# A change to a kernel

A Trainium2 kernel in raw Bass. Each change is traced through the code before it is run; then its result is given, and at the end why.

## The inputs

From the reference program:

~~~python
D_MODEL = 1024
BATCH = 1
SEQ = 1024
DEPTH = 1
BRANCH_WIDTH = D_MODEL // 2
N_BRANCHES = 3
GM_CHUNK = 128
GM_GROUPS = 8
GM_GROUP_DIM = BRANCH_WIDTH // GM_GROUPS
DN_HEADS = 4
DN_HEAD_DIM = BRANCH_WIDTH // DN_HEADS
DN_CHUNK = 64
CONV_WIDTH = 4
SB_HEADS = 8
SB_HEAD_DIM = BRANCH_WIDTH // SB_HEADS
SB_BLOCK = 128
D_FF = 4 * D_MODEL
NORM_EPS = 1e-6
PROJ_SIZES = (BRANCH_WIDTH, BRANCH_WIDTH, BRANCH_WIDTH, BRANCH_WIDTH, BRANCH_WIDTH, BRANCH_WIDTH, DN_HEADS, DN_HEADS, BRANCH_WIDTH, BRANCH_WIDTH, BRANCH_WIDTH, N_BRANCHES * D_MODEL)
P_IN = 9 * BRANCH_WIDTH + 2 * DN_HEADS + N_BRANCHES * D_MODEL
kernel_name = "hybrid_gated_gmlp_deltanet_stickbreaking"
_drawn_inputs = setup_inputs
def setup_inputs(seed: int = 0) -> dict:
    key = jax.random.key(seed)
    ks = jax.random.split(key, 16)
    f32 = jnp.float32
    nrm = lambda k, shp: jax.random.normal(k, shp, f32)
    x = nrm(ks[0], (BATCH, SEQ, D_MODEL))
    norm_g = 1.0 + 0.05 * nrm(ks[1], (DEPTH, 4, D_MODEL))
    w_in = nrm(ks[2], (DEPTH, D_MODEL, P_IN)) * D_MODEL ** -0.5
    b_in = 0.01 * nrm(ks[3], (DEPTH, P_IN))
    sgu_ln_g = 1.0 + 0.05 * nrm(ks[4], (DEPTH, BRANCH_WIDTH))
    sgu_ln_b = 0.01 * nrm(ks[5], (DEPTH, BRANCH_WIDTH))
    w_spatial = nrm(ks[6], (DEPTH, GM_GROUPS, GM_CHUNK, GM_CHUNK)) * GM_CHUNK ** -0.5
    b_spatial = 1.0 + 0.05 * nrm(ks[7], (DEPTH, GM_GROUPS, GM_CHUNK))
    conv_w = nrm(ks[8], (DEPTH, CONV_WIDTH, 3 * BRANCH_WIDTH)) * CONV_WIDTH ** -0.5
    a_log = jnp.log(jax.random.uniform(ks[9], (DEPTH, DN_HEADS), f32, 1.0, 16.0))
    dt = jnp.exp(jax.random.uniform(ks[10], (DEPTH, DN_HEADS), f32, float(np.log(1e-3)), float(np.log(1e-1))))
    dt_bias = dt + jnp.log(-jnp.expm1(-dt))
    dn_norm_g = 1.0 + 0.05 * nrm(ks[11], (DEPTH, DN_HEAD_DIM))
    w_branch = nrm(ks[12], (DEPTH, N_BRANCHES, BRANCH_WIDTH, D_MODEL)) * BRANCH_WIDTH ** -0.5
    w_out = nrm(ks[13], (DEPTH, D_MODEL, D_MODEL)) * D_MODEL ** -0.5
    w_ff1 = nrm(ks[14], (DEPTH, D_MODEL, D_FF)) * D_MODEL ** -0.5
    w_ff2 = nrm(ks[15], (DEPTH, D_FF, D_MODEL)) * D_FF ** -0.5
    return {"x": x, "norm_g": norm_g, "w_in": w_in, "b_in": b_in,
            "sgu_ln_g": sgu_ln_g, "sgu_ln_b": sgu_ln_b, "w_spatial": w_spatial, "b_spatial": b_spatial,
            "conv_w": conv_w, "a_log": a_log, "dt_bias": dt_bias, "dn_norm_g": dn_norm_g,
            "w_branch": w_branch, "w_out": w_out, "w_ff1": w_ff1, "w_ff2": w_ff2}
def setup_inputs(seed=0):
    import zlib
    import numpy as np
    out = dict(_drawn_inputs(seed))
    spreads = {}
    factors = {'b_in': 4.605, 'sgu_ln_g': 4.056, 'sgu_ln_b': 8.0, 'b_spatial': 2.834, 'dn_norm_g': 2.815}
    for name, (base, spread) in spreads.items():
        noise = np.random.default_rng([zlib.crc32(name.encode()), seed]).standard_normal(out[name].shape)
        drawn = base * np.exp(spread * noise) if base else spread * noise
        out[name] = jnp.asarray(drawn.astype(out[name].dtype))
    for name, factor in factors.items():
        out[name] = (out[name] * factor).astype(out[name].dtype)
    return out
~~~

## The kernel

This version passes the check below. Parts that the changes do not touch are left out, as marked.

~~~python
import concourse.bass as bass
from concourse import mybir
from contextlib import ExitStack
import numpy as np
P = 128
D = 1024
S = 1024
KT = D // P
HALF = 512
BW = 512
EPS = 1e-6
NCH = S // P
# ... lines 13 to 21 left out
N_ST = 12
# ... lines 23 to 45 left out
def hybrid_decoder_layer(nc, xT, w_stream, w_bd, w_spT, cols_in, consts_in, outT):
# ... lines 47 to 53 left out
    fT = nc.dram_tensor("hidden", (KT, P, S), f32, kind="Internal").ap()
    qT = nc.dram_tensor("hidden_quarters", (7, 16, P, HALF), f32, kind="Internal").ap()
# ... lines 56 to 62 left out
    with top:
# ... lines 64 to 266 left out
        f_sqr, f_hr, f_lr = sem("f_sqr"), sem("f_hr"), sem("f_lr")
        e_sq, e_added, e_total, e_ln, e_root = (sem(n) for n in ("e_sq", "e_added", "e_total", "e_ln", "e_root"))
        st_mm, st_hi, st_lo, st_sum, st_copy, st_add, st_f = z_ready, b_ready, keep_ready, p_ready, turned, av_done, a_ready
        MM0, HI0, LO0, SUM0, COPY0, ADD0, F0 = 96, 96, 96, 96, 96, 1 + 48, 96
        t_scl, t_sum, t_hi, t_lo = dn_scan_mm, dn_scan_ev, g_turned, g_bias
        TSCL0, TSUM0, THI0, TLO0 = 64, 60, 8, 8
        f_st, FST0 = [at_loaded, vT_loaded], (128, 64)
        q_st, Q0 = dn_b, 24
        h_sum, HSUM0 = g_scaled, 4
        r_ld, RLD0 = [dn_loaded, dn_z, dn_rows, gu_load], (192, 64, 128, 32)
        w_ld, WLD0 = [raw_loaded[0], yc_ld[0], raw_loaded[1], yc_ld[1]], (16 * 64, 16, 16 * 64, 16)
        old_ld, old_st, OLD0, old_sum, OLDSUM0 = yc_ld[2], yc_ld[3], 16, masks_set, 7
# ... lines 279 to 404 left out
        class Beside:
            def __init__(self, n0, weights, funcs):
                self.n0, self.funcs, self.slot, self.at, self.sum = n0, funcs, 0, 0, 0.0
                self.weights, self.total, self.split = weights, 32 * len(funcs), 0
            def steps(self):
# ... lines 410 to 412 left out
                out = range(self.at, end)
                self.at = end
# ... lines 415 to 432 left out
        def dve_beside(dve, b, lag=0):
            b.steps()
            end = b.at if b.at == b.total else b.at - lag
            while 16 * b.split + 16 <= end:
# ... lines 437 to 488 left out
        for m in range(N_ST):
            SEQ += ([(m + 1, 1)] if m + 1 < N_ST else []) + [(m, 4), (m, 3)]
            SEQ += [(m + 1, p) for p in (2, 6, 5, 7)] if m + 1 < N_ST else []
# ... lines 492 to 506 left out
        QP = {1: 0, 2: 1, 3: 2, 4: 3, 5: 4, 6: 5, 7: 6}
# ... lines 508 to 520 left out
        SUM_OF = {c: SUM0 + 4 * N_ST + 1 + sum(x[0] in (5, 6, 7, 3) for x in CH[:c]) for c in range(N_CH) if CH[c][0] in (5, 6, 7, 3)}
        PHASES = (1, 2, 5, 6, 7, 4, 3)
        U0 = {p: 16 * i for i, p in enumerate(PHASES)}
        LAST_USE = {2: -1, 5: 12, 6: 28, 7: 56, 4: 60, 3: 76}
        HALVES, LOADED, NEEDS = {}, {}, {}
        at, users, counts = 0, [None] * 4, list(WLD0)
        for c, (p, np_, kq) in enumerate(CH):
            wide = 2 if p in (5, 7, 3) else 1
            at += at % 2 if wide == 2 else 0
            HALVES[c] = [(at + j) % 4 for j in range(wide)]
# ... lines 531 to 537 left out
            at += wide
# ... lines 539 to 554 left out
        def cell(p, kq, lower):
# ... lines 556 to 558 left out
            return a[:, 4 * (kq % 2):4 * (kq % 2) + 4, half_of(kq // 2)]
# ... lines 560 to 563 left out
        FRONT = {(N_ST - 1, 2): [0, 1], (N_ST - 1, 6): [2, 3, 4, 5], (N_ST - 1, 7): [6, 7], (N_ST - 1, 4): [8]}
        PREP = {0: [9], 1: [10, 11, 12], 2: [13, 14, 15]}
# ... lines 566 to 574 left out
        LO_SLOT = {u: c for c, us in PREP.items() for u in us}
        def ring(u):
            h = 2 + u % 2 if u >= 96 else u % 4
            at = f_t[h][:] if h < 2 else mixed_half(7, h - 2) if u < 16 else sum_x1[:, HALF * (h - 2):HALF * (h - 2) + HALF]
            n = RLD0[h] + 16 * (u // 4 + 1 if u < 96 else 24 + (u - 96) // 2 + 1)
            return at, h, n
        def ring_before(u):
            return u - (2 if u >= 96 else 4)
# ... lines 583 to 590 left out
        def half_of(hf):
            return slice(HALF * hf, HALF * hf + HALF)
        def half_pass(n0):
            return [(b, n0 + b // 2, b % 2) for b in range(8)]
        def half_product(pe, n, s, hf, a_hi, a_lo, fills, ready=None):
            pe.wait_ge(lo_ready[s], n + 1)
            pe.wait_ge(bank_read[s], 1 + fills)
            t = half_of(hf)
# ... lines 599 to 605 left out
        def total_of(pe, hf, squares, added, total):
            pe.wait_ge(*added)
            nc.tensor.matmul(d_bank[hf][:], ones[:], squares[:, half_of(hf)], start=True, stop=True).then_inc(total, 1)
        def inverse_norm(act, hf, out, total, ln, root):
            act.wait_ge(total, hf + 1)
            nc.scalar.activation(out[:, half_of(hf)], d_bank[hf][:], ACT.Ln, scale=1.0 / D, bias=eps).then_inc(ln, 1)
            act.wait_ge(ln, hf + 1)
            nc.scalar.activation(out[:, half_of(hf)], out[:, half_of(hf)], ACT.Exp, scale=-0.5).then_inc(root, 1)
        block = top.enter_context(nc.Block())
        @block.sync
        def _(sp):
# ... lines 617 to 632 left out
            for one in (*stored, dn_yst, *dn_taken, *y_stored, at_read, av_done, ml_ready, f_lr):
# ... lines 634 to 663 left out
            def store_y(i, T):
                sp.wait_ge(av_read, 2 + 8 * i + (4 if T else 8))
                sp.dma_start(yT[8 + i, :, half_of(T)], a_y[:, half_of(T)]).then_inc(y_stored[T], 16)
# ... lines 667 to 766 left out
            def load_x(r):
                hf, q = divmod(r, 4)
                t = half_of(hf)
                sp.dma_start(x_fin[:, 2 * q:2 * q + 2, t], xT[2 * q:2 * q + 2, :, t].rearrange("k p s -> p k s")).then_inc(x_ld[r], 16)
            def load_x1(r):
                hf, q = divmod(r, 4)
                t = half_of(hf)
# ... lines 774 to 782 left out
            def store_hidden(e, row, hf):
                sp.wait_ge(f_sqr, e + 1)
                sp.dma_start(fT[row, :, half_of(hf)], f_t[e % 2][:]).then_inc(f_st[e % 2], 16)
# ... lines 786 to 797 left out
            def store_event(m, c):
                sp.wait_ge(f_sqr, 16 + 4 * m + EVENTS[c])
                sp.dma_start(qT[QP[QUARTERS[c]], 4 + m], place(m, c)).then_inc(q_st[m % 2], 16)
            def store_sum(m, c):
                sp.wait_ge(h_sum, HSUM0 + 4 * m + SUMS[c])
                sp.dma_start(qT[QP[QUARTERS[c]], 4 + m], place(m, c)).then_inc(q_st[m % 2], 16)
            def load_old(t):
                if t:
                    sp.wait_ge(old_st, OLD0 + 64 * t)
                else:
                    for v in range(2):
                        sp.wait_ge(f_st[v], FST0[v] + 16 * 8)
                    sp.wait_ge(t_lo, TLO0 + 16)
                for h, (row, hf) in enumerate(((t, 0), (t, 1), (4 + t, 0), (4 + t, 1))):
                    sp.dma_start(ring(h)[0], fT[row, :, half_of(hf)]).then_inc(old_ld, 16)
            def store_old(t):
                sp.wait_ge(old_sum, OLDSUM0 + 4 * t + 4)
                for h, p in enumerate((5, 7, 4, 6)):
                    sp.dma_start(qT[QP[p], t], ring(h)[0]).then_inc(old_st, 16)
            def load_quarter(u):
                p, j = PHASES[u // 16], u % 16
                at, h, n = ring(u)
                if u < 4:
                    sp.wait_ge(old_st, OLD0 + 64 * 4)
                else:
                    if u in (18, 19):
                        sp.wait_ge(st_f, F0 + 4 * N_ST)
                    sp.wait_ge(f_lr, 1 + ring_before(u) + 1)
                if u in (14, 15):
                    sp.wait_ge(q_st[u % 2], Q0 + 16 * (42 if u == 14 else 38))
                if u == 47:
                    sp.wait_ge(q_st[1], Q0 + 16 * 42)
                source = qT[QP[p], j] if j >= 4 or p in (5, 6, 7, 4) else fT[j if p == 1 else 4 + j, :, half_of(1 if p == 3 else 0)]
                sp.dma_start(at, source).then_inc(r_ld[h], 16)
            def load_raw(c):
                p, np_, kq = CH[c]
                if c < 4:
                    sp.wait_ge(lo_ready[1], PAIR_ST + N_ST)
                    sp.wait_ge(st_sum, SUM0 + 4 * N_ST)
                    sp.wait_ge(lo_ready[0], PAIR_ST + N_ST)
                for x in NEEDS[c]:
                    sp.wait_ge(*((st_sum, SUM_OF[x]) if x in SUM_OF else (c_low, CUP0 + x + 1)))
                w = [w_stream[44 + 8 * kq + np_, s] for s in range(2)]
                k1, k2 = slice(0, HALF), slice(HALF, 2 * HALF)
                if p == 5:
                    sp.dma_start(w_raw[HALVES[c][0] // 2][:], w[1]).then_inc(w_ld[HALVES[c][0]], 16)
                    return
                one = w[0][:, k1] if p in (1, 6, 7) else w[0][:, k2] if p in (2, 3) else w[1][:, k2]
                sp.dma_start(raw_half(HALVES[c][0]), one).then_inc(w_ld[HALVES[c][0]], 16)
                if p == 7:
                    sp.dma_start(raw_half(HALVES[c][1]), w[1][:, k1]).then_inc(w_ld[HALVES[c][1]], 16)
                if p == 3:
                    if (np_, kq) == (0, 0):
                        for v in range(2):
                            sp.wait_ge(f_st[v], FST0[v] + 16 * (8 + 8))
                    sp.dma_start(raw_half(HALVES[c][1]), sT[4 * np_ + kq]).then_inc(w_ld[HALVES[c][1]], 16)
            late = []
            for i in range(len(SEQ) + 2):
                now, late = late, []
                m, p = SEQ[i - 1] if 0 < i <= len(SEQ) else (0, 0)
                if p in EVENT_AT and p != 3:
                    late.append((m, EVENT_AT[p]))
                for one in now:
                    store_event(*one)
                if i == 2:
                    for s in range(2):
                        load_st(1, s)
                if p in (4, 3) and m + 2 < N_ST:
                    load_st(m + 2, 0 if p == 4 else 1)
                if p == 4 and 1 <= m < N_ST - 1:
                    for c in ("t1", "t3", "t2"):
                        store_sum(m - 1, c)
                if p == 3 and 1 <= m < N_ST - 1:
                    store_sum(m - 1, "t4")
                if p == 7 and m % 2 == 1 and m <= 7:
                    load_old((m - 1) // 2)
                if p == 5 and m % 2 == 1 and 3 <= m <= 9:
                    store_old((m - 3) // 2)
                if (m, p) == (N_ST - 2, 3):
                    for c in range(4):
                        load_raw(c)
                    for u in range(4):
                        load_quarter(u)
                if (m, p) == (N_ST - 1, 6):
                    load_quarter(4)
                    load_quarter(5)
                if (m, p) == (N_ST - 1, 5):
                    for u in range(6, 10):
                        load_quarter(u)
                if (m, p) == (N_ST - 1, 7):
                    for c in ("t1", "t3", "t2", "t4"):
                        store_sum(m - 1, c)
# ... lines 890 to 896 stand in the diff
                sp.dma_start(x_end[:, 2 * q:2 * q + 2, t], x1T[2 * q:2 * q + 2, :, t].rearrange("k p s -> p k s")).then_inc(x1_back[r], 16)
            for c in range(-1, N_CH):
# ... lines 899 to 907 stand in the diff
                if x in SUM_OF and CH[x][0] == 6:
                    sp.wait_ge(st_sum, SUM_OF[x])
                    sp.dma_start(sT[4 * CH[x][1] + CH[x][2]], temp(x)).then_inc(f_st[CH[x][2] % 2], 16)
                if c == 96:
                    sp.wait_ge(st_mm, MM0 + 84 + 96)
                    for hf in range(2):
                        sp.wait_ge(x1_st[hf], 16 * KT)
                    for r in range(8):
                        load_x1(r)
            for hf in range(2):
                for k in range(KT):
                    sp.wait_ge(out_ready, KT * hf + k + 1)
                    sp.dma_start(outT[k, :, half_of(hf)], mixed[:, k, half_of(hf)]).then_inc(out_st, 16)
            sp.wait_ge(out_st, 16 * 2 * KT)
        @block.scalar
        def _(act):
            exp_ln_tables()
            act.wait_ge(g_loaded, 16)
            def root0(hf):
                t = slice(HALF * hf, HALF * hf + HALF)
                act.wait_ge(x_ss, hf + 1)
                nc.scalar.activation(rstd0[:, t], d_bank[hf][:], ACT.Ln, scale=1.0 / D, bias=eps).then_inc(x_ln, 1)
                act.wait_ge(x_ln, hf + 1)
                nc.scalar.activation(rstd0[:, t], rstd0[:, t], ACT.Exp, scale=-0.5).then_inc(x_root, 1)
            for hf in range(2):
                t = slice(HALF * hf, HALF * hf + HALF)
                for k in range(KT):
                    if hf == 0 and k in (0, 2, 3):
                        first_hi(act, max(0, k - 2), 1 if k else 0)
                    if (hf, k) == (0, 0):
                        act.wait_ge(x_first, 16)
                    else:
                        act.wait_ge(x_in[4 * hf + k // 2], 16)
                    nc.scalar.activation(pre_hi[:, k, t], x_sb[:, k, t], ACT.Copy, scale=cols[:, V_NORM + k:V_NORM + k + 1]).then_inc(x_hi, 1)
                    if k == 0:
                        nc.scalar.activation(sum0[:, t], x_sb[:, k, t], ACT.Square).then_inc(x_sq, 1)
                    else:
                        c = 7 * hf + k - 1
                        if c >= 2:
                            act.wait_ge(x_sum, c - 1)
                        nc.scalar.activation(sq0[c % 2][:], x_sb[:, k, t], ACT.Square).then_inc(x_sq, 1)
                    if (hf, k) == (0, 0):
                        first_hi(act, 1, 0)
                    if hf and k in (4, 5):
                        split_hi(act, 1, k - 4, free=True)
            act.wait_ge(ones_set, 2)
            root0(0)
            root0(1)
            act.wait_ge(loaded, 32)
            nc.scalar.activation(wbd_parts[:], ident[:, None, :].broadcast_to([P, KT, P]), ACT.Copy, scale=0.0).then_inc(wbd_zero, 1)
            act.wait_ge(wbd_zero, 1)
            nc.scalar.activation(wbd_parts[:, :, 0:8], wbd[:], ACT.Copy).then_inc(small, 1)
            def normal_upper(k):
                act.wait_ge(ht_ready, k + 1)
                nc.scalar.activation(act_hi[:, k, :], h_t[k % 2][:], ACT.Copy).then_inc(ht_hi, 1)
            for hf in range(2):
                for s in range(2):
                    finish_projection(act, 0, s, hf)
            for n in range(1, N_PRE):
                for s in range(2):
                    for hf in range(2):
                        finish_projection(act, n, s, hf)
                        if hf:
                            split_hi(act, n + 1, s)
                        if n < 3:
                            normal_upper(4 * (n - 1) + 2 * s + hf)
            with act.Fori(N_PRE, N_SB - 1) as i:
                for s in range(2):
                    act_block(act, i, s, ACT.Identity)
            act.wait_ge(small, 3)
            nc.scalar.activation(bd_beta[:], bd[:, :, 0:4].rearrange("p n h -> p h n"), ACT.Sigmoid).then_inc(small, 1)
            act.wait_ge(small, 6)
            nc.scalar.activation(bt[2][:], bt[1][:], ACT.Exp).then_inc(small, 1)
            act.wait_ge(small, 7)
            nc.scalar.activation(bt[2][:], bt[2][:], ACT.Ln, bias=1.0).then_inc(small, 1)
            for h in range(4):
                last = nc.scalar.activation(bt[3][:, h, :], cols[:, V_ALOG + h:V_ALOG + h + 1].broadcast_to([P, NCH]), ACT.Exp)
            last.then_inc(small, 1)
            act_block(act, N_SB - 1, 0, ACT.Identity)
            act.wait_ge(small, 12)
# ... lines 988 to 1141 left out
                            gate_sigmoid(act, 12 * i + 2 * q + dd, hf)
                        if (i, q) == (0, 1):
                            if r == 0:
                                for v in range(2):
                                    act.wait_ge(stored[v], 1 + 16 * PAIR_BR)
                            split_yc_hi(act, r)
                    split_hi(act, n + 1, s)
                    if q % 3 == 2:
                        for dd in range(2):
                            d = 4 * i + 2 * (q // 3) + dd
                            act.wait_ge(m_added, 16 * i + 8 * (q // 3) + 6 + 2 * dd)
                            settle(act)
                            nc.scalar.activation(tile_of(act_hi, d), m_acc[:, dd, :], ACT.Copy).then_inc(mh_ready, 1)
            exp_ln_tables()
            def take_x1(hf, k):
                t = half_of(hf)
                c = KT * hf + k
                act.wait_ge(x1_ready, c + 1)
                if c >= 2:
                    act.wait_ge(c_added, 1 + c - 1)
                nc.scalar.activation(c_sq[c % 2][:, 0:HALF], mixed[:, k, t], ACT.Square).then_inc(c_squared, 1)
                nc.scalar.activation(act_hi[:, k, t], mixed[:, k, t], ACT.Copy, scale=cols[:, V_NORM + 16 + k:V_NORM + 17 + k]).then_inc(c_hi, 1)
                act.dma_start(x1T[k, :, t], mixed[:, k, t]).then_inc(x1_st[hf], 16)
            for hf in range(2):
                t = half_of(hf)
                for b, n, s in half_pass(PAIR_OUT + 4 * hf):
                    fill = FILLS_OUT + n - PAIR_OUT
                    act.wait_ge(blk_done[s], n + 1)
                    nc.scalar.activation(mixed[:, b, t], g_bank[s][:], ACT.Copy).then_inc(bank_read[s], 1)
                    split_hi(act, n + 1, s)
                    act.wait_ge(bank_read[s], 1 + fill + 1)
                    if 8 * hf + b >= 2:
                        act.wait_ge(o_added, 1 + 8 * hf + b - 1)
                    nc.scalar.activation(n_sq[s][:], mixed[:, b, t], ACT.Square).then_inc(o_sq, 1)
                    if hf:
                        if b == 0:
                            inverse_norm(act, 0, root_out, o_total, o_ln, o_root)
                        for k in TILES_AT[b]:
                            take_x1(0, k)
            def square_hidden(e):
                act.wait_ge(bank_read[e % 2], 1 + FILLS_OUT + PAIR_FF - PAIR_OUT + e // 2 + 1)
                nc.scalar.activation(f_t[e % 2][:], f_t[e % 2][:], ACT.Square).then_inc(f_sqr, 1)
            def square_event(m, c):
                act.wait_ge(st_f, F0 + 4 * m + EVENTS[c])
                nc.scalar.activation(place(m, c), place(m, c), ACT.Square).then_inc(f_sqr, 1)
            def scaled_x1(k):
                nc.scalar.activation(mixed[:, k, :], mixed[:, k, :], ACT.Copy, scale=cols[:, V_NORM + 16 + k:V_NORM + 17 + k]).then_inc(t_scl, 1)
            def sum_upper(kk, p):
                act.wait_ge(t_sum, TSUM0 + 4 * kk + 4)
                k, t = (kk, half_of(0)) if p == 5 else (kk, half_of(1)) if p == 7 else (kk + 4, half_of(0)) if p == 4 else (kk + 4, half_of(1))
                nc.scalar.activation(quarter(p, 0)[:, kk, :], mixed[:, k, t], ACT.Copy).then_inc(t_hi, 1)
            def later_upper(m, p):
                act.wait_ge(st_sum, SUM0 + 4 * m + {5: 1, 7: 2, 6: 3, 3: 4}[p])
                if m:
                    act.wait_ge(st_mm, MM[m - 1, p])
                elif p == 5:
                    act.wait_ge(blk_done[1], PAIR_ST)
                hi, lo, k = W_OF[p]
                nc.scalar.activation(hi[:, k:k + 4, :], s_t[{5: 0, 7: 1, 6: 2, 3: 0}[p]][:, 0:HALF].rearrange("p (k c) -> p k c", c=P), ACT.Copy).then_inc(st_hi, 1)
            def fourth_upper(m):
                act.wait_ge(raw_loaded[1], 16 * (PAIR_ST + m) + 16)
                act.wait_ge(*((st_mm, MM[m - 1, 4]) if m else (blk_done[1], PAIR_ST)))
                nc.scalar.activation(w_hi[1][:, 4:8, :], w_raw[1][:, HALF:2 * HALF].rearrange("p (k c) -> p k c", c=P), ACT.Copy).then_inc(hi_ready[1], 1)
            def first_upper(m):
                act.wait_ge(raw_loaded[0], 16 * (PAIR_ST + m) + 16)
                act.wait_ge(*((st_mm, MM[m - 1, 2]) if m else (blk_done[0], PAIR_ST)))
                nc.scalar.activation(w_hi[0][:], w_raw[0][:].rearrange("p (k c) -> p k c", k=KT), ACT.Copy).then_inc(hi_ready[0], 1)
            def copy_product(m, p):
                act.wait_ge(st_mm, MM[m, p])
                if m:
                    act.wait_ge(st_add, ADD0 + 3 * (m - 1) + ADDS[{1: "11", 6: "12", 7: "22"}[p]])
                nc.scalar.activation({1: p_first, 6: p_second, 7: p_third}[p], z_bank[m % 2][:], ACT.Copy).then_inc(st_copy, 1)
            def quarter_upper(u):
                p, j = PHASES[u // 16], u % 16
                at, h, n = ring(u)
                act.wait_ge(r_ld[h], n)
                if p == 1:
                    act.wait_ge(st_mm, MM[N_ST - 1, (1, 2, 6, 3)[j // 4]])
                elif p == 2:
                    act.wait_ge(st_mm, MM[N_ST - 1, 3])
# ... lines 1222 to 1227 stand in the diff
                    act.wait_ge(st_sum, SUM_OF[c])
                else:
                    for h, n in LOADED[c]:
                        act.wait_ge(w_ld[h], n)
                nc.scalar.activation(weight_slot(c, 0), weight_source(c).rearrange("p (k c) -> p k c", c=P), ACT.Copy).then_inc(c_up, 1)
            def square_out(i):
                b, hf, slot = SQUARES[i]
                if i == 0:
                    act.wait_ge(f_lr, 1 + 96)
                if i >= 2:
                    act.wait_ge(e_added, 1 + i - 1)
                if hf and b % 2 == 0:
                    act.wait_ge(ev_d, EV0 + 12 + b // 2 + 1)
                elif hf:
                    act.wait_ge(ev_d, EV0 + 12)
                elif b % 2:
                    act.wait_ge(ev_a, EV0 + 8 + b // 2 + 1)
                else:
                    act.wait_ge(ev_d, EV0 + 4)
                nc.scalar.activation(n_sq[i % 2][:], mixed_half(b, hf), ACT.Square).then_inc(e_sq, 1)
            for hf in range(2):
                for b, n, s in half_pass(PAIR_FF + 4 * hf):
                    if b == 0:
                        inverse_norm(act, hf, root_x1, c_total, c_ln, c_root)
                        if hf == 0:
                            inverse_norm(act, 1, root_out, o_total, o_ln, o_root)
                    if hf == 0:
                        for k in TILES_FF1[b]:
                            take_x1(1, k)
                    if n + 1 < PAIR_ST:
                        split_hi(act, n + 1, s)
                    elif b == 6:
                        first_upper(0)
                    square_hidden(8 * hf + b)
                    if hf:
                        if b == 0:
                            act.wait_ge(c_lo, 2 * KT)
                            for v in range(2):
                                act.wait_ge(x1_st[v], 16 * KT)
                        if b < 4:
                            scaled_x1(b)
                            scaled_x1(4 + b)
                        for c in QUARTERS_UP[b]:
                            sum_upper(c // 3, (5, 7, 4)[c % 3])
                        if b == 7:
                            later_upper(0, 6)
            late = []
            for i in range(len(SEQ) + 1):
                now, late = late, []
                m, p = SEQ[i - 1] if i else (0, 0)
                more = m + 1 < N_ST
                if p in COPIES:
                    copy_product(m, p)
                for one in now:
                    square_event(*one)
                if p in EVENT_AT:
                    late.append((m, EVENT_AT[p]))
                if i == 0:
                    for kk in range(4):
                        sum_upper(kk, 6)
                if i == 1:
                    later_upper(0, 5)
                    later_upper(0, 7)
                if i == 2:
                    fourth_upper(0)
                    later_upper(0, 3)
                if p == 6 and more:
                    first_upper(m + 1)
                if p == 5 and more:
                    later_upper(m + 1, 6)
                    later_upper(m + 1, 5)
                if p == 7 and more:
                    later_upper(m + 1, 7)
                if p == 4 and more:
                    fourth_upper(m + 1)
                if p == 3 and more:
                    later_upper(m + 1, 3)
                if (m, p) == (N_ST - 1, 4):
                    chunk_upper(0)
# ... lines 1307 to 1312 stand in the diff
                    act.wait_ge(st_mm, MM0 + 84 + c)
                    if p == 1:
                        act.wait_ge(q_st[0], Q0 + 16 * 42)
                    b, hf = {1: (2 * np_, 0), 5: (2 * np_ + 1, 1), 4: (2 * np_ + 1, 0)}[p]
                    if p == 5 and np_ == 0:
                        act.wait_ge(q_st[1], Q0 + 16 * 42)
                    if p == 4 and np_ == 0:
                        act.wait_ge(c_low, CUP0 + 64)
                    nc.scalar.activation(mixed_half(b, hf), chunk_bank(p, np_)[:], ACT.Copy).then_inc(ev_a, 1)
                if c + 2 < N_CH:
# ... lines 1323 to 1328 stand in the diff
                    if slot == c:
                        square_out(i)
                if c == 99:
                    inverse_norm(act, 0, root_out, e_total, e_ln, e_root)
            square_out(15)
            inverse_norm(act, 1, root_out, e_total, e_ln, e_root)
        @block.tensor
        def _(pe):
            pe.wait_ge(ones_set, 1)
            for n in range(WARM):
                nc.tensor.matmul(c_bank[:, 0:P], ones[:], ones[:], start=True, stop=True)
            def sum0_product(hf):
                t = slice(HALF * hf, HALF * hf + HALF)
                pe.wait_ge(x_sum, 7 * hf + 7)
                nc.tensor.matmul(d_bank[hf][:], ones[:], sum0[:, t], start=True, stop=True).then_inc(x_ss, 1)
            first_banks = (g_bank, z_bank)
            for hf in range(2):
                pe.wait_ge(bank_read[hf], 1)
                t = slice(HALF * hf, HALF * hf + HALF)
                for k in range(KT):
                    for s in range(2):
                        first = hf == 0 and k == 0
                        if first:
                            pe.wait_ge(first_up, s + 1)
                        if (hf, k) == (0, 4):
                            pe.wait_ge(lo_ready[s], 1)
                        if s == 0:
                            pe.wait_ge(x_hi, KT * hf + k + 1)
                        o = first_banks[s][hf][:]
                        nc.tensor.matmul(o, fw_hi[s][:, k, :], pre_hi[:, k, t], start=(k == 0), stop=False)
                        if first and s == 0:
                            for n in range(4):
                                nc.tensor.matmul(c_bank[:, 0:P], ones[:], ones[:], start=True, stop=True)
                        if s == 0:
                            pe.wait_ge(x_lo, KT * hf + k + 1)
                        nc.tensor.matmul(o, fw_hi[s][:, k, :], pre_lo[:, k, t], start=False, stop=False)
                        if first:
                            pe.wait_ge(first_low, s + 1)
                        last = nc.tensor.matmul(o, fw_lo[s][:, k, :], pre_hi[:, k, t], start=False, stop=(k == KT - 1))
                        if k == KT - 1:
                            last.then_inc(half_ready if hf == 0 else blk_done[s], 1)
                sum0_product(hf)
            for s in range(2):
                for hf in range(2):
                    pe.wait_ge(bank_read[hf], 1 + 2 + s)
                    for k in range(KT):
                        product_step(pe, 1, s, hf, k, pre_hi, pre_lo)
            with pe.Fori(2, N_PRE) as i:
                for s in range(2):
                    pe_block(pe, i, s, pre_hi, pre_lo, 0)
            pe.wait_ge(ht_lo, KT)
            pe.wait_ge(small, 2)
            for hf in range(2):
                t = slice(HALF * hf, HALF * hf + HALF)
                for k in range(KT):
                    nc.tensor.matmul(z_bank[hf][:], wbd_parts[:, k, :], act_hi[:, k, t], start=(k == 0), stop=False)
                    last = nc.tensor.matmul(z_bank[hf][:], wbd_parts[:, k, :], act_lo[:, k, t], start=False, stop=(k == KT - 1))
                last.then_inc(bd_mm, 1)
            for s in range(2):
                pe_block(pe, N_SB - 2, s, act_hi, act_lo, 0)
            pe.wait_ge(bdT_ready, 2)
            for n in range(NCH):
                for part in range(2):
                    last = nc.tensor.matmul(c_bank[:, 8 * n:8 * n + 8], bdT[:, P * n:P * n + P], ident[0:16, 8 * part:8 * part + 8],
                                            start=(part == 0), stop=(part == 1))
            last.then_inc(bd_mm, 1)
            pe_block(pe, N_SB - 1, 0, act_hi, act_lo, 0)
            pe.wait_ge(small, 11)
            nc.tensor.matmul(z_bank[1][:, 0:32], up_incl, bd_g[:].rearrange("p h n -> p (h n)"), start=True, stop=True).then_inc(bd_mm, 1)
            product_half(pe, N_SB - 1, 1, 0, act_hi, act_lo, 2 * N_SB - 1)
            pe.wait_ge(small, 14)
            for r, t in enumerate((bd_gc, bd_beta)):
                last = nc.tensor.transpose(c_bank[0:4 * NCH, P * r:P * r + P], t[:].rearrange("p h n -> p (h n)"), ident)
            last.then_inc(bd_mm, 1)
            product_half(pe, N_SB - 1, 1, 1, act_hi, act_lo, 2 * N_SB - 1)
            leave_phase(pe)
            pe.wait_ge(small, 15)
            b = Beside(PAIR_AT, AT_SLOTS, (ACT.Identity,) * 8)
            def scores(X):
                i, x = divmod(X, NBK)
# ... lines 1409 to 1605 left out
            def seventh(m, p):
# ... lines 1607 to 1613 left out
                if p == 1 and m >= 2:
                    pe.wait_ge(st_f, F0 + 4 * (m - 2) + EVENTS["21"])
# ... lines 1616 to 1634 left out
            for c, (p, np_, kq) in enumerate(CH):
                pe.wait_ge(c_low, CUP0 + c + 1)
                if np_ == 0:
                    pe.wait_ge(f_lr, 1 + U0[p] + 4 * kq + 4)
                if kq == 0:
                    if p == 1:
                        pe.wait_ge(*((st_f, F0 + 4 * (8 + np_) + EVENTS["21"]) if np_ >= 2 else (bank_read[np_], 1 + FILLS_F2)))
                    elif p == 2:
                        pe.wait_ge(*((ev_d, EV0 + np_ - 1) if np_ >= 2 else (st_add, ADD0 + 3 * N_ST)))
# ... lines 1644 to 1664 left out
            nc.tensor.matmul(d_bank[1][:], ones[:], sum_sq[:, half_of(1)], start=True, stop=False)
# ... lines 1666 to 1668 left out
        def _(dve):
# ... lines 1670 to 2024 left out
            def scale_out(hf, k):
                if k == 0:
                    dve.wait_ge(o_root, hf + 1)
                nc.vector.scalar_tensor_tensor(mixed[:, k, half_of(hf)], mixed[:, k, half_of(hf)], cols[:, V_NORM + 8 + k:V_NORM + 9 + k],
                                               root_out[:, half_of(hf)], ALU.mult, ALU.mult).then_inc(c_scaled, 1)
            def add_x(hf, k):
                dve.wait_ge(c_scaled, KT * hf + k + 1)
                dve.wait_ge(x_ld[4 * hf + k // 2], 32)
                nc.vector.tensor_tensor(mixed[:, k, half_of(hf)], mixed[:, k, half_of(hf)], x_fin[:, k, half_of(hf)], ALU.add).then_inc(x1_ready, 1)
            def split_x1(hf, k):
                t = half_of(hf)
# ... lines 2036 to 2050 left out
            for hf in range(2):
                t = half_of(hf)
# ... lines 2053 to 2059 left out
            def ff_root(e, hf):
                if e >= 2:
                    dve.wait_ge(f_st[e % 2], FST0[e % 2] + 16 * (e // 2))
                nc.vector.scalar_tensor_tensor(f_t[e % 2][:], g_bank[e % 2][:], 0.0, root_x1[:, half_of(hf)], ALU.max, ALU.mult).then_inc(bank_read[e % 2], 1)
            def sums_x1(kk):
                dve.wait_ge(t_scl, TSCL0 + 2 * kk + 2)
                a, c = mixed[:, kk, half_of(0)], mixed[:, kk, half_of(1)]
                d, e = mixed[:, 4 + kk, half_of(0)], mixed[:, 4 + kk, half_of(1)]
# ... lines 2068 to 2073 left out
            def sum_lower(kk, p):
                dve.wait_ge(t_hi, THI0 + (12 + kk + 1 if p == 6 else 3 * kk + (5, 7, 4).index(p) + 1))
                k, t = (kk, half_of(0)) if p == 5 else (kk, half_of(1)) if p == 7 else (kk + 4, half_of(0)) if p == 4 else (kk + 4, half_of(1))
# ... lines 2077 to 2104 left out
            def hidden(m, c):
                f = place(m, c)
                dve.wait_ge(q_st[m % 2], Q0 + 16 * 7 * (m // 2))
# ... lines 2108 to 2121 left out
                nc.vector.scalar_tensor_tensor(f, whole, 0.0, root_x1[:, half_of(int(c[1]) - 1)], ALU.max, ALU.mult).then_inc(st_f, 1)
            def hidden_sum(m, c):
                if c == "t1":
                    dve.wait_ge(f_sqr, 16 + 4 * m + 4)
                    dve.wait_ge(q_st[m % 2], Q0 + 16 * 7 * (m // 2))
# ... lines 2127 to 2130 left out
            def old_sums(t, half):
                f11, f12, f21, f22 = (ring(h)[0] for h in range(4))
                if half == 0:
                    dve.wait_ge(old_ld, OLD0 + 64 * (t + 1))
# ... lines 2135 to 2142 left out
            def quarter_lower(u):
                p, j = PHASES[u // 16], u % 16
                dve.wait_ge(f_hr, u + 1)
                at, h, n = ring(u)
                nc.vector.tensor_tensor(cell(p, j // 4, 1)[:, j % 4, :], at, cell(p, j // 4, 0)[:, j % 4, :].bitcast(f32), ALU.subtract).then_inc(f_lr, 1)
# ... lines 2148 to 2153 left out
            def chunk_sum(c):
# ... lines 2155 to 2158 left out
                if p == 5:
# ... lines 2160 to 2162 left out
                    elif kq == 0:
                        dve.wait_ge(q_st[1], Q0 + 16 * 42)
                        dve.wait_ge(f_lr, 1 + 16)
# ... lines 2166 to 2168 left out
                if past is None:
                    dve.wait_ge(st_lo, LO0 + 4 * N_ST)
                    dve.wait_ge(st_add, ADD0 + 3 * N_ST)
                else:
                    dve.wait_ge(c_low, CUP0 + past + 1)
                    if CH[past][0] == 6:
                        dve.wait_ge(f_st[kq % 2], FST0[kq % 2] + 16 * (8 + 2 * CH[past][1] + CH[past][2] // 2 + 1))
# ... lines 2176 to 2195 left out
            def scale_end(hf, k):
                nc.vector.scalar_tensor_tensor(mixed[:, k, half_of(hf)], mixed[:, k, half_of(hf)], cols[:, V_NORM + 24 + k:V_NORM + 25 + k],
                                               root_out[:, half_of(hf)], ALU.mult, ALU.mult).then_inc(e_scaled, 1)
            def add_end(hf, k):
                dve.wait_ge(e_scaled, KT * hf + k + 1)
                dve.wait_ge(x1_back[4 * hf + k // 2], 48)
                o = mixed[:, k, half_of(hf)]
                nc.vector.tensor_tensor(o, o, x_end[:, k, half_of(hf)], ALU.add).then_inc(out_ready, 1)
            def add_square(i):
# ... lines 2205 to 2207 left out
                nc.vector.tensor_tensor(sum_sq[:, half_of(hf)], sum_sq[:, half_of(hf)], n_sq[i % 2][:], ALU.add).then_inc(e_added, 1)
# ... lines 2209 to 2228 left out
            for i in range(len(SEQ) + 1):
                m, p = SEQ[i - 1] if i else (0, 0)
                more = m + 1 < N_ST
# ... lines 2232 to 2239 left out
                if p in EVENT_AT:
                    hidden(m, EVENT_AT[p]) if (m, p) != (N_ST - 1, 3) else None
# ... lines 2242 to 2267 left out
                if (m, p) == (N_ST - 1, 5):
                    for c in ("t1", "t3", "t2", "t4"):
                        hidden_sum(m - 1, c)
                if (m, p) == (N_ST - 1, 4):
                    chunk_lower(0)
                    chunk_lower(1)
                for u in FRONT.get((m, p), []):
                    quarter_lower(u)
            for c in range(N_CH):
                if c and CH[c - 1][2] == 3 and CH[c - 1][0] in (2, 6, 7, 3):
                    take_chunk(c - 1)
                if c == 0:
                    hidden(N_ST - 1, "12")
                    dve.wait_ge(st_add, ADD0 + 3 * N_ST)
# ... lines 2282 to 2286 left out
                for u in PREP.get(c, []):
                    quarter_lower(u)
                if 9 <= c < 17 and c % 2:
                    hidden_sum(N_ST - 1, ("t1", "t3", "t2", "t4")[(c - 9) // 2])
# ... lines 2291 to 2385 left out
~~~

## The check

Each version is built for the chip and then run in the instruction-level simulator with its race detector on. The run must end, and the outputs must be finite and agree with the reference within bounds. A version can fail by a data race, a semaphore race, a deadlock, NaN or inf, wrong values, a read of memory that it has not written, or a refusal by the build. The simulator fills memory that was never written with NaN and refuses most reads of bytes that still belong to an earlier tile.

## Change 1, to the kernel above

~~~diff
--- before.py
+++ after.py
@@ -890,7 +890,7 @@
                 if (m, p) == (N_ST - 1, 4):
                     for u in (10, 11):
                         load_quarter(u)
-            last_quarter, last_raw = 11, 3
+            last_raw = 3
             def load_x1(r):
                 hf, q = divmod(r, 4)
                 t = half_of(hf)
@@ -899,9 +899,6 @@
                 while last_raw + 1 < N_CH and last_raw + 1 <= c + 5 and all(used_at(x) <= c for x in NEEDS[last_raw + 1]):
                     last_raw += 1
                     load_raw(last_raw)
-                while last_quarter + 1 < 112 and LO_SLOT.get(ring_before(last_quarter + 1), -1) <= c:
-                    last_quarter += 1
-                    load_quarter(last_quarter)
                 if 9 <= c < 17 and c % 2 == 0:
                     store_sum(N_ST - 1, ("t1", "t3", "t2", "t4")[(c - 10) // 2])
                 x = c + 3
@@ -1222,6 +1219,21 @@
                 else:
                     act.wait_ge(st_mm, MM0 + 84 + LAST_USE[p] + j // 4 + 1)
                 nc.scalar.activation(cell(p, j // 4, 0)[:, j % 4, :], at, ACT.Copy).then_inc(f_hr, 1)
+            def later_quarter(u):
+                p, j = PHASES[u // 16], u % 16
+                at, h, n = ring(u)
+                if u < 4:
+                    act.wait_ge(old_st, OLD0 + 64 * 4)
+                else:
+                    if u in (18, 19):
+                        act.wait_ge(st_f, F0 + 4 * N_ST)
+                    act.wait_ge(f_lr, 1 + ring_before(u) + 1)
+                if u in (14, 15):
+                    act.wait_ge(q_st[u % 2], Q0 + 16 * (42 if u == 14 else 38))
+                if u == 47:
+                    act.wait_ge(q_st[1], Q0 + 16 * 42)
+                source = qT[QP[p], j] if j >= 4 or p in (5, 6, 7, 4) else fT[j if p == 1 else 4 + j, :, half_of(1 if p == 3 else 0)]
+                act.dma_start(at, source).then_inc(r_ld[h], 16)
             def chunk_upper(c):
                 act.wait_ge(st_mm, MM0 + 84 + c - 3 if c >= 4 else MM[N_ST - 1, (1, 2, 5, 4)[c]])
                 if c in SUM_OF:
@@ -1307,6 +1319,9 @@
                     chunk_upper(1)
                 for u in FRONT.get((m, p), []):
                     quarter_upper(u)
+            for v in range(2):
+                act.wait_ge(f_st[v], FST0[v] + 16 * 8)
+            last_quarter = 11
             for c in range(N_CH):
                 if c and CH[c - 1][2] == 3 and CH[c - 1][0] in (1, 5, 4):
                     p, np_, kq = CH[c - 1]
@@ -1323,6 +1338,9 @@
                     chunk_upper(c + 2)
                 for u in PREP.get(c, []):
                     quarter_upper(u)
+                while last_quarter + 1 < 112 and LO_SLOT.get(ring_before(last_quarter + 1), -1) < c:
+                    last_quarter += 1
+                    later_quarter(last_quarter)
                 if c == 1:
                     square_event(N_ST - 1, "12")
                 for i, (b, hf, slot) in enumerate(SQUARES):
~~~

### Trace

1. The hunks, in order.
   - SP, before the chunk loop: `last_quarter` is dropped and only `last_raw = 3` stays.
   - SP chunk loop: the `while` that called `load_quarter` for u = 12..111 is removed, with its waits on `f_lr`, `st_f` and `q_st`.
   - ACT: `later_quarter(u)` is added. It has the same waits, source and target `ring(u)` as `load_quarter`, but issues from `act` and increments `r_ld[h]`.
   - ACT, after the SEQ loop: two waits `f_st[v] >= FST0[v] + 128`, then `last_quarter = 11`.
   - ACT chunk loop: after the `PREP` uppers, a `while` issues `later_quarter` where `LO_SLOT.get(ring_before(...), -1) < c`. The old test was `<= c`, with SP starting at c = -1.

2. Legality. `act.dma_start(at, source)` is a plain fp32 copy from DRAM to SBUF. The Trainium skill's DMA page gives plain transfers to SP or ACT, so the operand is allowed. `x1T` is already stored from ACT with `act.dma_start`. The names `ring`, `PHASES`, `QP`, `fT` and `qT` are defined in the enclosing scope. Nothing here refuses.

3. Who still issues u = 0..11? The SP SEQ loop issues 0..3 after (N_ST-2, 3), 4 and 5 after (11, 6), 6..9 after (11, 5), and 10 and 11 after (11, 4). ACT starts at 12, so there is no gap and no double load.

4. The new `f_st` waits. `store_hidden` increments `f_st[e % 2]` for e = 0..15, eight times 16 per parity. This gives FST0 + 128, exactly the value waited for. Later increments come from the `sT` stores of p = 6 chunks. Those need products whose operands ACT produces after this wait, so they cannot help to meet it. The waits pass.

5. Load 12, first trip. `ring_before(12)` is 8, and 8 is in `FRONT` rather than the shown `PREP`, so `LO_SLOT.get` gives -1, and -1 < 0 holds at c = 0. The target is `f_t[0]`.
   - Does anything still read `f_t[0]`? Quarter 8 was read by ACT in `quarter_upper(8)` and by DVE in `quarter_lower(8)`. `f_lr >= 1 + 8 + 1` covers the DVE read, and the ACT read comes before it through `f_hr`.
   - The source is `qT[0, 12]`, which is m = 8. `hidden(10, ...)` waits for `q_st[0] >= Q0 + 16*35`, the full count through m = 8. ACT has since waited on `st_f` for m = 10 in `square_event`. The stored data has landed.

6. Load 13. `ring_before(13)` is 9. `PREP = {0: [9], ...}` gives `LO_SLOT[9] = 0`. At c = 0 the test 0 < 0 is false. At c = 1 it is 0 < 1, so load 13 is issued at the end of c = 1 and waits for `f_lr >= 11`. DVE does lower 9 at its c = 0, whose upper ACT performed at c = 0. The source is m = 9, covered by the m = 11 `q_st[1]` count of 35. This one is fine.

7. Uppers at c = 1 are `PREP[1] = [10, 11, 12]`. Loads 10 and 11 come from SP and load 12 from ACT at c = 0. All were issued before ACT waits for them.

8. Load 14. `ring_before(14)` is 10 and `LO_SLOT[10] = 1`. At the end of c = 1, the test is 1 < 1, which is false, so the `while` stops with `last_quarter = 13`. The next chance is the end of iteration c = 2.
   But in iteration c = 2 ACT first runs `for u in PREP.get(c, []): quarter_upper(u)` with `PREP[2] = [13, 14, 15]`, and the `while` stands after it in the same body.

9. What does `quarter_upper(14)` wait for? `ring(14)` gives h = 14 % 4 = 2 and n = RLD0[2] + 16 * (14 // 4 + 1) = 128 + 64 = 192. The increments on `r_ld[2]` so far are u = 2, 6 and 10, three times 16, so it stands at 128 + 48 = 176. The fourth increment is load 14's own. Only `later_quarter(14)` can issue it, and that sits behind this wait on the same ACT program. SP no longer issues it. `act.wait_ge(r_ld[h], n)` is therefore never met.

10. Could another increment lift `r_ld[2]`? It is `dn_rows`, whose earlier phase ended at the base 128. The next ring-2 load is u = 18, which is also ACT's and later. The printed tail of SP raises `x1_back`, `w_ld`, `q_st`, `f_st` and `out_st`, never `r_ld`.
    Could the unprinted lines between `PREP` and `LO_SLOT` move 14? They would have to override literal entries. The printed DVE loop uses the same `PREP`, and the old SP rule `<= c` issued 14 at c = 1, in time for c = 2. The literals are consistent with that rule.

11. Does the rest of the machine stop? DVE's `quarter_lower(14)` waits for `f_hr >= 15`, which ACT never gives. PE needs `f_lr >= 1 + U0[1] + 4*3 + 4 = 17` for the p = 1 chunk with kq = 3, so it stalls too. SP then waits for chunk events and never finishes. This is a closed wait of ACT on itself, on every schedule.

12. The remaining suspicion is the shared `q_st[1]` with 38 of 42 stores. Could ACT's wait at u = 15 be met by stores 39 to 42? Those are `store_sum(N_ST - 1, ...)`, gated by `h_sum` from DVE at c >= 9. DVE reaches that only after `quarter_lower(15)`, which needs load 15. The counts cannot mix, so no semaphore race precedes the stall. The `r_ld` increments from two issuers are separated too, because each load waits for the lower of its predecessor in the ring.

13. Weighing. Loads 12 and 13 are ordered and race free, and nothing before c = 2 on ACT shows a fault. The certain fault is at ACT c = 2: `quarter_upper(14)` waits for a load that the same engine issues only afterwards, because `< c` together with the placement after the uppers delays it by one iteration. The forecast is a deadlock.

Verdict before the run: it deadlocks (chance of passing: 3 in 100).

### Result

The version deadlocked.

~~~text
DeadlockException: Deadlock detected!
simulate(): machine quiescent with 41 timeline(s) still parked — deadlock:
  core 0 I-1105: parked on SemWait { wait: SyncWait { sync_type: semaphore, id: 107, ant_name: Some("lo_ready0"), wait_mode: sem_ge_imm, wait_value: Some(70), wait_reg: None }, receive_overhead_ns: 0 }
  core 0 I-13667: parked on SemWait { wait: SyncWait { sync_type: semaphore, id: 247, ant_name: Some("f_lr"), wait_mode: sem_ge_imm, wait_value: Some(17), wait_reg: None }, receive_overhead_ns: 29 }
  core 0 I-18262: parked on SemWait { wait: SyncWait { sync_type: semaphore, id: 246, ant_name: Some("f_hr"), wait_mode: sem_ge_imm, wait_value: Some(15), wait_reg: None }, receive_overhead_ns: 7 }
~~~

## Trying a fix

Steps 8, 9 and 11 found it. `f_hr` 15 is DVE in `quarter_lower(14)`; `f_lr` 17 is PE's kq = 3 chunk of p = 1. The `lo_ready0` line and the unlisted timelines are not placed. ACT must issue each load before its upper, whatever `PREP` groups.

~~~diff
--- before.py
+++ after.py
@@ -1338,4 +1338,7 @@
                     chunk_upper(c + 2)
                 for u in PREP.get(c, []):
+                    while last_quarter < u:
+                        last_quarter += 1
+                        later_quarter(last_quarter)
                     quarter_upper(u)
                 while last_quarter + 1 < 112 and LO_SLOT.get(ring_before(last_quarter + 1), -1) < c:
~~~

Loads 14 and 15 now precede their uppers at c = 2, and the same holds in every later slot, even one holding both a quarter and its ring predecessor. Loads keep their order and waits, so the `r_ld` counts stand. The risk is the remaining early `while`: load 47 can hold ACT for `q_st[1]` while SP needs a later chunk. An ordering that SP alone supplied could also be missing. Both look unlikely. Chance of passing: 77 in 100.

The patched version passed the check.

The run confirms that the cycle is gone, in the simulator only; the patched version was not run on a chip. The patch cures the fault: the loads stay with ACT and keep their waits. Loads 14 and 15 are now issued directly before their own uppers. No second fault showed, so the forecast's risk at load 47 did not occur.

## Why change 1 failed

The rule comes from the code: a wait cannot be met when its only missing increment comes later in the same engine's program. Before the change SP issued these loads in its own program, so ACT could stand at an upper while SP went on to issue the load. A chip would hang too (not run), because the unsatisfiable wait is in the program itself; the Trainium skill's page on debugging hangs lists such waits as a cause.

The trace in hindsight. The forecast was right, by the right cause. Steps 8 and 9 decided it and hold; step 11's consequences for DVE and PE stand in the message. Step 7 states an order for loads 10 and 11 that the printed code does not give, since SP issues them in its own program; ACT's waits for them were met all the same, as DVE's parking at `f_hr` 15 shows.

Steps 8 to 10 rest on the printed `PREP` literals while lines between them and `LO_SLOT` are left out; step 10 says so, and the value at which DVE was parked agrees with them. The ordering claims of steps 5, 6 and 12 are supported by the patched version passing, in the simulator only.

To carry over. When DMA issue moves from a separate queue's program into the engine that consumes the data, list for each consumer wait the iteration and position at which that same engine now issues the load, and check that it comes before the wait.
